# A change to a kernel

A Trainium2 kernel in Tile for eight cores. Each change is traced through the code before it is run; then its result is given, and at the end why.

## The inputs

From the reference program:

~~~python
D_MODEL = 1024
BATCH = 1
SEQ = 512
DEPTH = 1
DEC_BATCH = 1
DEC_SEQ = 256
PAST_LEN = 128
HEAD_DIM = 64
A_Q_HEADS = 8
A_KV_HEADS = 2
A_GROUP = A_Q_HEADS // A_KV_HEADS
B_WINDOWS = (128, 512, 2048)
B_DILATIONS = (1, 4, 16)
B_N_GROUPS = len(B_WINDOWS)
B_HEADS_PER_GROUP = 4
B_HEADS = B_N_GROUPS * B_HEADS_PER_GROUP
D_FF = 4 * D_MODEL
GRID_W = 64
AXIAL_THETA = 10000.0
PARTIAL_THETA = 500000.0
PARTIAL_ROPE_DIM = HEAD_DIM // 4
Q_BLOCK = 128
EPS = 1e-6
A_Q_W = A_Q_HEADS * HEAD_DIM
A_KV_W = A_KV_HEADS * HEAD_DIM
B_W = B_HEADS * HEAD_DIM
B_OUT_W = B_HEADS_PER_GROUP * HEAD_DIM
IN_SPLITS = (A_Q_W, A_KV_W, A_KV_W, B_W, B_W, B_W, D_MODEL, D_MODEL)
IN_W = sum(IN_SPLITS)
kernel_name = "hybrid_axial_gqa_dilated_encoder"
_drawn_inputs = setup_float32
def setup_float32(seed: int = 0) -> dict:
    key = jax.random.key(0)
    ks = jax.random.split(key, 13)
    f32 = jnp.float32
    def w(k, shape, fan_in):
        return jax.random.normal(k, shape, f32) * (fan_in ** -0.5)
    def gain(k, shape):
        return 1.0 + 0.02 * jax.random.normal(k, shape, f32)
    return {
        "x_prompt": jax.random.normal(ks[0], (BATCH, SEQ, D_MODEL), f32),
        "x_sample": jax.random.normal(ks[1], (DEC_BATCH, DEC_SEQ, D_MODEL), f32),
        "w_in": w(ks[2], (DEPTH, D_MODEL, IN_W), D_MODEL),
        "w_a_out": w(ks[3], (DEPTH, A_Q_W, D_MODEL), A_Q_W),
        "w_b_out": w(ks[4], (DEPTH, B_OUT_W, D_MODEL), B_OUT_W),
        "w_out": w(ks[5], (DEPTH, D_MODEL, D_MODEL), D_MODEL),
        "g_mix": gain(ks[6], (DEPTH, D_MODEL)),
        "q_gain": gain(ks[7], (DEPTH, HEAD_DIM)),
        "k_gain": gain(ks[8], (DEPTH, HEAD_DIM)),
        "g_mlp": gain(ks[9], (DEPTH, D_MODEL)),
        "w_up": w(ks[10], (DEPTH, D_MODEL, D_FF), D_MODEL),
        "w_down": w(ks[11], (DEPTH, D_FF, D_MODEL), D_FF),
        "g_final": gain(ks[12], (D_MODEL,)),
    }
def setup_float32(seed=0):
    import zlib
    import numpy as np
    out = dict(_drawn_inputs(seed))
    spreads = {}
    factors = {'g_mix': 8.0, 'q_gain': 8.0, 'k_gain': 8.0, 'g_mlp': 9.121, 'g_final': 8.251}
    for name, (base, spread) in spreads.items():
        noise = np.random.default_rng([zlib.crc32(name.encode()), seed]).standard_normal(out[name].shape)
        drawn = base * np.exp(spread * noise) if base else spread * noise
        out[name] = __import__('jax').numpy.asarray(drawn.astype(out[name].dtype))
    for name, factor in factors.items():
        out[name] = (out[name] * factor).astype(out[name].dtype)
    return out
def setup_inputs():
    return {k: jnp.asarray(v).astype(jnp.bfloat16) for k, v in setup_float32(0).items()}
~~~

## The kernel

This version passes the check below. Parts that the changes do not touch are left out, as marked.

~~~python
import numpy as np
import ml_dtypes
import concourse.bass as bass
import concourse.tile as tile
from concourse import mybir
G8 = [list(range(8))]
BF = mybir.dt.bfloat16
F16 = mybir.dt.float16
F32 = mybir.dt.float32
ALU = mybir.AluOpType
AF = mybir.ActivationFunctionType
AX = mybir.AxisListType
EPS = 1e-6
NEG = -1.0e30
OWN = (0, 1, 4)
OTH = (2, 3, 5)
# ... lines 17 to 19 left out
def _tile_pos(tau, h):
    p = np.arange(128)
    hh = h if tau in OWN else 1 - h
# ... lines 23 to 25 left out
def _tables():
    tab = np.zeros((2, 128, 6, 160), np.float16)
    fa = 10000.0 ** (-(np.arange(16) * 2.0) / 32)
    fb = 500000.0 ** (-(np.arange(8) * 2.0) / 16)
    for h in range(2):
        for i, tau in enumerate(OWN + OTH):
# ... lines 32 to 35 left out
            ang = np.concatenate([ar, ar, ac, ac], 1)
            ab = np.concatenate([ab, ab], 1)
            tab[h, :, i] = np.concatenate([np.cos(ang), np.sin(ang), np.cos(ab), np.sin(ab)], 1)
    return tab
def _masks():
    m = np.zeros((2, 128, 16, 128), np.float32)
    def win(q, k, half, dil):
        d = q[:, None] - k[None, :]
        return (np.abs(d) <= half) & (d % dil == 0)
    for h in range(2):
        oks = []
        for tau in OWN:
            q = _tile_pos(tau, h)
            kts = (0, 1, 2, 3) if tau < 4 else (4, 5)
            oks += [win(q, _tile_pos(kt, h), 64, 1) for kt in kts]
            oks += [win(q, q, 256, 4), win(q, q, 1024, 16)]
# ... lines 52 to 67 stand in the diff
    j = pid_s & 3
    h = (pid_s >> 2) & 1
    oh = 1 - h
    j1 = (pid_s >> 1) & 1
    j0 = pid_s & 1
    h_act = (nc.scalar.partition_id() >> 2) & 1
    h_dve = (nc.vector.partition_id() >> 2) & 1
    eye = np.eye(128, dtype=np.float32)
    tab_d = nc.inline_tensor(_tables(), name="rope_tab")
    msk_d = nc.inline_tensor(_masks(), name="att_mask")
    idb_d = nc.inline_tensor(eye.astype(ml_dtypes.bfloat16), name="ident_b")
    idh_d = nc.inline_tensor(eye.astype(np.float16), name="ident_h")
    sel_d = nc.inline_tensor(_sel(), name="sel_c")
    pair_d = nc.inline_tensor(_pair(), name="pair_c")
    w_in = ins["w_in"][0]
    xp = ins["x_prompt"][0]
    xs = ins["x_sample"][0]
    with tc.sbuf_pool(name="sb", bufs=1) as sb, tc.psum_pool(name="pt", bufs=2) as pt, tc.psum_pool(name="pm", bufs=3) as pm, \
            tc.sbuf_pool(name="wk", bufs=2) as wk, tc.sbuf_pool(name="ov", bufs=1) as ovl:
        def T(shape, dt, name):
            return sb.tile(shape, dt, name=name)
        def O(shape, dt, name, offset):
            return ovl.tile(shape, dt, name=name, offset=offset)
        def MM():
            return pm.tile([128, 2, 512], F32, name="mm")
        ident = T([128, 128], BF, "ident")
        identh = T([128, 128], F16, "identh")
        masks = T([128, 16, 128], BF, "masks")
        tab = T([128, 6, 160], F16, "tab")
# ... lines 97 to 116 stand in the diff
        wg = T([128, 8, 256], BF, "wg")
        wgs = T([128, 8, 256], F16, "wgs")
        wa = T([128, 4, 1024], BF, "wa")
        wb = T([128, 2, 1024], BF, "wb")
        wo = T([128, 8, 1024], BF, "wo")
        wu = T([128, 8, 512], BF, "wu")
        wd = T([128, 4, 1024], BF, "wd")
        xp4 = xp.rearrange("(a f) d -> f a d", f=4)
        xs4 = xs.rearrange("(a f) d -> f a d", f=4)
        S = nc.sync
        def ld_x(tau):
            hh = h if tau in OWN else oh
            if tau >= 4:
                for c1 in range(2):
                    S.dma_start(out=x_t[tau][c1 * 64:(c1 + 1) * 64, :], in_=xs4[bass.ds(2 * hh + c1, 1)].rearrange("o a d -> (o a) d"))
# ... lines 132 to 161 stand in the diff
        S.dma_start(out=x_own[0:64, :], in_=xo_src.rearrange("b f a d -> (b f a) d"))
        xo_src = xs.rearrange("(b a f) d -> b f a d", b=2, f=4)[bass.ds(j0, 1)][:, bass.ds(2 * h + j1, 1)]
        S.dma_start(out=x_own[64:96, :], in_=xo_src.rearrange("b f a d -> (b f a) d"))
        S.dma_start(out=gmlp[:], in_=ins["g_mlp"][0].rearrange("(k p) -> p k", p=128))
        wov = ins["w_out"][0].rearrange("(k p) c -> p k c", p=128)
        for c in range(2):
            S.dma_start(out=wo[:, 4 * c:4 * c + 4, :], in_=wov[:, 4 * c:4 * c + 4, :])
# ... lines 169 to 193 stand in the diff
        def xpose(tau):
            i = (OWN + OTH).index(tau)
            tp = pt.tile([128, 8, 128], BF, name="tp")
            for k in range(8):
                nc.tensor.transpose(tp[:, k, :], x_t[tau][:, k * 128:(k + 1) * 128], ident[:])
            if i % 2:
                nc.scalar.activation(xT[:, :, tau, :], tp[:], AF.Copy)
            else:
# ... lines 202 to 317 stand in the diff
            tau = OWN[i]
            k0, nk = (0, 4) if i < 2 else (4, 2)
            w = nk * 128
            nb = nk + 2
            msk = masks[:, 6 * i:6 * i + nb, :]
            sa = MM()
            for hd in range(2):
                nc.tensor.matmul(sa[:, hd, 0:w], QX[0:64, i, hd, :], KT[0:64, k0:k0 + nk, :].rearrange("p t c -> p (t c)"), start=True, stop=True)
            nma = wk.tile([128, 2], F32, name="nma")
            nc.vector.tensor_reduce(nma[:], sa[:, :, 0:w], axis=AX.X, op=ALU.max, negate=True)
            dg = wk.tile([128, 2, 128], BF, name="dg")
            for hd in range(2):
                nc.vector.tensor_scalar(dg[:, hd, :], ident[:], nma[:, hd:hd + 1], None, ALU.mult)
            sbt = MM()
            sf = sbt[:].rearrange("p a b -> p (a b)")
            nc.tensor.matmul(sf[:, 0:w], ident[:], msk[:, 0:nk, :].rearrange("p t c -> p (t c)"), start=True, stop=False, skip_group_check=True)
            nc.tensor.matmul(sf[:, 0:w], QX[64:128, i, 0, :], KT[64:128, k0:k0 + nk, :].rearrange("p t c -> p (t c)"), start=False, stop=True, skip_group_check=True)
            for g in range(2):
                c0 = w + 128 * g
                nc.tensor.matmul(sf[:, c0:c0 + 128], ident[:], msk[:, nk + g, :], start=True, stop=False, skip_group_check=True)
# ... lines 338 to 341 left out
            nc.vector.tensor_scalar(mk[:, 0:nb, :], msk, nmb[:], None, ALU.add)
            st = MM()
            for b in range(nk // 2):
                nc.tensor.matmul(st[:, b, :], onesb[:], dg[:].rearrange("p a c -> p (a c)").unsqueeze(1).to_broadcast([128, 2, 256]), start=True, stop=False, skip_group_check=True)
                for e in range(2):
                    nc.tensor.matmul(st[:, b, e * 256:e * 256 + 256], KT[0:64, k0 + 2 * b + e, :], QX[0:64, i, 0:2, :].rearrange("p a c -> p (a c)"), start=False, stop=e == 1, skip_group_check=True)
            PA = wk.tile([128, 4, 2, 128], BF, name="PA")
            nc.scalar.activation(PA[:, 0:nk].rearrange("p a b c -> p (a b c)"), st[:].rearrange("p a b -> p (a b)")[:, 0:nk * 256], AF.Exp, scale=0.125)
            st2 = MM()
            s2 = st2[:].rearrange("p a b -> p (a b)")
            for b in range(nb):
                if b < nk:
                    kap, qap = KT[64:128, k0 + b, :], QX[64:128, i, 0, :]
                else:
                    kap, qap = QX[64:128, i, 3 + b - nk, :], QX[64:128, i, 1 + b - nk, :]
                nc.tensor.matmul(s2[:, b * 128:b * 128 + 128], mk[:, b, :], ident[:], start=True, stop=False, skip_group_check=True)
                nc.tensor.matmul(s2[:, b * 128:b * 128 + 128], kap, qap, start=False, stop=True, skip_group_check=True)
            PB = wk.tile([128, 6, 128], BF, name="PB")
            nc.scalar.activation(PB[:, 0:nb].rearrange("p a c -> p (a c)"), s2[:, 0:nb * 128], AF.Exp, scale=0.125)
# ... lines 361 to 369 stand in the diff
            nc.vector.reciprocal(rd[:], ov[:, :, 64:65].rearrange("p a o -> p (a o)"))
            on = wk.tile([128, 3, 64], BF, name="on")
            nc.vector.scalar_tensor_tensor(on[:], ov[:, :, 0:64], 0.5, rd[:].unsqueeze(2).to_broadcast([128, 3, 64]), ALU.mult, ALU.mult)
            to = pt.tile([128, 8, 128], BF, name="tp")
            nc.tensor.transpose(to[:, 0, :], on[:, 0:2, :].rearrange("p a d -> p (a d)"), ident[:])
            nc.tensor.transpose(to[0:64, 1, :], on[:, 2, :], ident[:])
            ns, f0, fw = (2, 0, 64) if i < 2 else (4, 64, 32)
            for sd, src, P in ((sendA, to[:, 0, :], 128), (sendB, to[0:64, 1, :], 64)):
                for dup in range(2):
                    b0 = 4 * dup + (2 * i if i < 2 else 0)
                    dst = sd[:, b0:b0 + ns, f0:f0 + fw]
                    sv = src.rearrange("p (s f) -> p s f", f=fw)
                    if dup:
# ... lines 383 to 390 stand in the diff
            (rs,) = cc.sems
            n1 = cc.remote_dma_broadcast_einops(recvA[:], sendA[:], remote_sem=rs, rearrange="R p S f -> S p R f")
            n2 = cc.remote_dma_broadcast_einops(recvB[:], sendB[:], remote_sem=rs, rearrange="R p S f -> S p R f")
            cc.wait_inc(rs, n1 + n2, acquire=[recvA[:], recvB[:]])
        oA = T([128, 4, 96], BF, "oA")
        oB = T([128, 2, 96], BF, "oB")
        nc.vector.tensor_copy(oA[:], recvA[:, bass.ds(4 * h_dve, 4), :])
        rB = recvB[:].rearrange("p (a b) f -> p a b f", b=2)
        for e in range(2):
            nc.vector.tensor_copy(oB[64 * e:64 * e + 64], rB[:, bass.ds(2 * h_dve, 2), e, :])
        mixT = T([128, 8, 96], BF, "mixT")
        for b in range(2):
            yab = MM()
            for mm in range(4):
                m = 4 * b + mm
                for k in range(4):
                    nc.tensor.matmul(yab[:, 0, mm * 96:mm * 96 + 96], wa[:, k, m * 128:(m + 1) * 128], oA[:, k, :], start=k == 0, stop=k == 3)
            for mm in range(4):
# ... lines 409 to 416 stand in the diff
        x1g = T([128, 8, 96], BF, "x1g")
# ... lines 418 to 429 stand in the diff
                cc.wait_inc(cc.sems[b], n1, acquire=[x1F[b][:]])
        xn = MM()
        x1x = O([96, 4, 257], F32, "x1x", 19456)
        s1 = wk.tile([96, 1], F32, name="s1")
        for n in range(2):
            for k in range(8):
                nc.tensor.matmul(xn[0:96, n, :], mixT[:, k, :], wo[:, k, n * 512:(n + 1) * 512], start=k == 0, stop=False)
            nc.tensor.matmul(xn[0:96, n, :], ident[0:96, 0:96], x_own[:, n * 512:(n + 1) * 512], start=False, stop=True)
        nc.scalar.activation(x1x[:, :, 0:256], xn[0:96].rearrange("p a (b c) -> p (a b) c", c=256), AF.Copy)
        junk = wk.tile([128, 1024], BF, name="junk")
        nc.scalar.activation(junk[0:96], xn[0:96].rearrange("p a b -> p (a b)"), AF.Square, accum_out=s1[:])
        ms = wk.tile([96, 1], F32, name="ms")
        nc.vector.tensor_scalar(ms[:], s1[:], 1.0 / 1024, EPS, ALU.mult, ALU.add)
# ... lines 443 to 462 stand in the diff
            nc.vector.tensor_tensor(uP[:, m].rearrange("p t r a -> p r t a"), rl[:].rearrange("p (r t a) -> p r t a", t=4, a=16), up[m // 2][:, m % 2, :].rearrange("p (r t a) -> p r t a", t=4, a=16), ALU.mult)
        for m2 in range(2):
            rl = wk.tile([128, 512], F32, name="rl")
            nc.scalar.activation(rl[:], up[2][:, m2, :], AF.Relu)
# ... lines 467 to 514 stand in the diff
~~~

## The check

Each version is built for the chip and then run in the instruction-level simulator with its race detector on. The run must end, and the outputs must be finite and agree with the reference within bounds. A version can fail by a data race, a semaphore race, a deadlock, NaN or inf, wrong values, a read of memory that it has not written, or a refusal by the build. The simulator fills memory that was never written with NaN and refuses most reads of bytes that still belong to an earlier tile. Tile gives a tile its slot at its first write; tiles of one tag take their slots in the order in which the code first writes them, while other ready work may be reordered; a deadlock over slots is found when the kernel is built.

## Change 1, to the kernel above

~~~diff
--- before.py
+++ after.py
@@ -52,16 +52,14 @@
         m[h] = np.where(np.stack(oks, 1), 0.0, NEG)
     return m.astype(ml_dtypes.bfloat16)
 def _sel():
-    s = np.zeros((128, 4, 64), np.float32)
+    s = np.zeros((128, 2, 32), np.float32)
     for p in range(128):
-        for t in range(4):
+        for t in range(2):
             s[p, t, 16 * t + p % 16] = 1.0
     return s.astype(ml_dtypes.bfloat16)
 def _pair():
     p = np.arange(128)
-    a = (p[:, None] % 64 == p[None] % 64)
-    b = (p[:, None] % 32 == p[None] % 32)
-    return np.stack([a, b], 1).astype(np.float32)
+    return (p[:, None] % 32 == p[None] % 32).astype(np.float32)
 def kernel(tc, ins, outs):
     nc = tc.nc
     pid_s = nc.sync.partition_id()
@@ -97,20 +95,16 @@
         gmix = T([128, 8], BF, "gmix")
         gmlp = T([128, 8], BF, "gmlp")
         qkg = T([128, 3, 64], BF, "qkg")
-        sel = T([128, 4, 64], BF, "sel")
-        pair = T([128, 2, 128], F32, "pair")
-        gfP = T([128, 512], BF, "gfP")
-        gfS = T([128, 256], BF, "gfS")
+        sel = T([128, 2, 32], BF, "sel")
+        pair = T([128, 128], F32, "pair")
+        gf = T([128, 256], BF, "gf")
         wq = O([128, 8, 832], BF, "wq", 0)
         wqs = O([128, 8, 832], F16, "wqs", 13312)
         x_t = [O([128, 1024], BF, f"x{i}", 26624 + 2048 * i) for i in range(6)]
         xT = O([128, 8, 6, 128], BF, "xT", 38912)
-        ysP = O([128, 4, 1024], BF, "ysP", 0)
-        ysS = O([128, 2, 1024], BF, "ysS", 8192)
-        yrP = O([128, 4, 1024], BF, "yrP", 26624)
-        yrS = O([128, 2, 1024], BF, "yrS", 34816)
-        finP = O([128, 8, 512], BF, "finP", 38912)
-        finS = O([128, 8, 256], BF, "finS", 47104)
+        ys = [O([128, 2, 1024], BF, f"ys{g}", 4096 * g) for g in range(3)]
+        yr = [O([128, 2, 1024], BF, f"yr{g}", 26624 + 4096 * g) for g in range(3)]
+        fin = [O([128, 8, 256], BF, f"fin{g}", 38912 + 4096 * g) for g in range(3)]
         uP = O([128, 4, 4, 8, 16], BF, "uP", 13312)
         uS = O([128, 4, 2, 8, 16], BF, "uS", 17408)
         x_own = T([96, 1024], BF, "x_own")
@@ -132,30 +126,37 @@
             else:
                 S.dma_start(out=x_t[tau][:], in_=xp4[bass.ds(2 * hh + tau % 2, 1)].rearrange("o a d -> (o a) d"))
         wv = w_in.rearrange("(k p) c -> p k c", p=128)
+        wv4 = w_in.rearrange("(k p) (g c) -> p k g c", p=128, c=256)
         def ld_w(k0, k1):
             def seg(slot, n, col):
                 S.dma_start(out=wq[:, k0:k1, 64 * slot:64 * slot + n], in_=wv[:, k0:k1, bass.ds(col, n)])
-            seg(2, 128, 128 * j)
-            seg(4, 64, 512 + 64 * j1)
-            seg(5, 64, 640 + 64 * j1)
-            for slot, base in ((6, 2304), (0, 2304 + 256), (1, 2304 + 512), (7, 1536), (8, 1536 + 256), (9, 1536 + 512), (10, 768), (11, 768 + 256), (12, 768 + 512)):
-                seg(slot, 64, base + 64 * j)
+            def seg3(slot, g0, g1):
+                for k in range(k0, k1):
+                    S.dma_start(out=wq[:, k, 64 * slot:64 * (slot + g1 - g0)].rearrange("p (g c) -> p g c", c=64), in_=wv4[:, k, g0:g1, bass.ds(64 * j, 64)])
+            seg(0, 128, 128 * j)
+            seg(2, 64, 512 + 64 * j1)
+            seg(3, 64, 640 + 64 * j1)
+            seg(4, 64, 2304 + 64 * j)
+            seg3(5, 6, 9)
+            seg3(8, 3, 6)
+            seg3(11, 10, 12)
         nc.scalar.dma_start(out=ident[:], in_=idb_d[:, :])
         nc.scalar.dma_start(out=gmix[:], in_=ins["g_mix"][0].rearrange("(k p) -> p k", p=128))
         nc.scalar.dma_start(out=identh[:], in_=idh_d[:, :])
         ld_x(0)
+        ld_w(0, 2)
         ld_x(1)
-        ld_w(0, 4)
+        ld_w(2, 5)
         ld_x(4)
-        ld_w(4, 8)
+        ld_w(5, 8)
+        S.dma_start(out=tab[:], in_=tab_d[bass.ds(h, 1)].rearrange("o p t c -> (o p) t c"))
+        for i, g in enumerate(("q_gain", "q_gain", "k_gain")):
+            nc.scalar.dma_start(out=qkg[:, i, :], in_=ins[g][0].partition_broadcast(128))
         for tau in OTH:
             ld_x(tau)
+        S.dma_start(out=masks[:], in_=msk_d[bass.ds(h, 1)].rearrange("o p t c -> (o p) t c"))
         S.dma_start(out=wg[:, :, 0:128], in_=wv[:, :, bass.ds(3072 + 128 * pid_s, 128)])
         S.dma_start(out=wg[:, :, 128:256], in_=wv[:, :, bass.ds(4096 + 128 * pid_s, 128)])
-        S.dma_start(out=tab[:], in_=tab_d[bass.ds(h, 1)].rearrange("o p t c -> (o p) t c"))
-        for i, g in enumerate(("q_gain", "q_gain", "k_gain")):
-            S.dma_start(out=qkg[:, i, :], in_=ins[g][0].partition_broadcast(128))
-        S.dma_start(out=masks[:], in_=msk_d[bass.ds(h, 1)].rearrange("o p t c -> (o p) t c"))
         S.dma_start(out=wa[:], in_=ins["w_a_out"][0].rearrange("(k p) c -> p k c", p=128))
         S.dma_start(out=wb[:], in_=ins["w_b_out"][0].rearrange("(k p) c -> p k c", p=128))
         xo_src = xp.rearrange("(b a f) d -> b f a d", b=2, f=4)[bass.ds(j0, 1)][:, bass.ds(2 * h + j1, 1)]
@@ -169,25 +170,23 @@
         S.dma_start(out=wu[:], in_=ins["w_up"][0].rearrange("(k p) c -> p k c", p=128))
         S.dma_start(out=wd[:], in_=ins["w_down"][0].rearrange("(k p) c -> p k c", p=128))
         S.dma_start(out=sel[:], in_=sel_d[:, :, :])
-        S.dma_start(out=pair[:], in_=pair_d[:, :, :])
-        for c in range(2):
-            S.dma_start(out=gfP[c * 64:c * 64 + 64, :], in_=ins["g_final"][c * 512:c * 512 + 512].partition_broadcast(64))
+        S.dma_start(out=pair[:], in_=pair_d[:, :])
         for c in range(4):
-            S.dma_start(out=gfS[c * 32:c * 32 + 32, :], in_=ins["g_final"][c * 256:c * 256 + 256].partition_broadcast(32))
+            S.dma_start(out=gf[c * 32:c * 32 + 32, :], in_=ins["g_final"][c * 256:c * 256 + 256].partition_broadcast(32))
         mhalf = T([128, 16], F32, "mhalf")
         nc.gpsimd.memset(mhalf[:], -0.5)
         onesb = T([128, 128], BF, "onesb")
         nc.gpsimd.memset(onesb[:], 1.0)
-        onesf = T([128, 128], F32, "onesf")
-        nc.gpsimd.memset(onesf[:], 1.0)
-        V = T([128, 6, 4, 65], BF, "V")
-        nc.gpsimd.memset(V[:, :, :, 64:65], 1.0)
+        zf = T([128, 3, 13, 66], F16, "zf")
+        nc.gpsimd.memset(zf[:, :, :, 64:65], 1.0)
+        zx = T([128, 3, 4, 66], F16, "zx")
+        nc.gpsimd.memset(zx[:, :, :, 64:65], 1.0)
         KT = T([128, 6, 128], F16, "KT")
         QX = T([128, 3, 5, 128], F16, "QX")
         def rstd(ss, n, P, scale, name):
             t = wk.tile([P, n], F32, name=name + "_m")
             nc.vector.tensor_scalar(t[:], ss, scale, EPS, ALU.mult, ALU.add)
-            r = T([P, n], F32, name + "_r")
+            r = wk.tile([P, n], F32, name=name + "_r")
             nc.gpsimd.tensor_tensor(r[:], t[:], mhalf[0:P, 0:n], ALU.pow)
             return r
         ssq = T([128, 6], F32, "ssq")
@@ -202,116 +201,107 @@
                 nc.vector.tensor_copy(xT[:, :, tau, :], tp[:])
             junk = wk.tile([128, 1024], BF, name="junk")
             nc.scalar.activation(junk[:], x_t[tau][:], AF.Square, accum_out=ssq[:, i:i + 1])
-        for tau in OWN:
-            xpose(tau)
+        def scale_w(k0, k1):
+            for k in range(k0, k1):
+                nc.vector.tensor_scalar(wqs[:, k, :], wq[:, k, :], gmix[:, k:k + 1], None, ALU.mult)
+        zo = [MM() for _ in range(3)]
+        def qkv(i, k0, k1):
+            for k in range(k0, k1):
+                nc.tensor.matmul(zo[i][:, 0, 0:384], xT[:, k, OWN[i], :], wqs[:, k, 0:384], start=k == 0, stop=k == 7)
+                nc.tensor.matmul(zo[i][:, 1, 0:448], xT[:, k, OWN[i], :], wqs[:, k, 384:832], start=k == 0, stop=k == 7)
+        xpose(0)
+        scale_w(0, 2)
+        qkv(0, 0, 2)
+        xpose(1)
+        qkv(1, 0, 2)
+        scale_w(2, 5)
+        qkv(0, 2, 5)
+        qkv(1, 2, 5)
+        xpose(4)
+        qkv(2, 0, 5)
         r_own = rstd(ssq[:, 0:3], 3, 128, 1.0 / 1024, "rown")
-        for k in range(8):
-            nc.vector.tensor_scalar(wqs[:, k, :], wq[:, k, :], gmix[:, k:k + 1], None, ALU.mult)
-        qko = T([128, 3, 9, 64], F16, "qko")
-        qkx = T([128, 3, 2, 64], F16, "qkx")
-        def rope_norm(z_a, z_b, dst_a, dst_b, nh, nb, ti, name):
-            n = 3 * nh
-            zr_ = z_a.rearrange("p t a d -> p (t a) d")
-            sq4 = wk.tile([128, 3, nh, 64], F32, name="sq" + name, bufs=1)
-            sq = sq4[:].rearrange("p t a d -> p (t a) d")
-            nc.vector.tensor_tensor(sq, zr_, zr_, ALU.mult)
-            s3 = wk.tile([128, n], F32, name="s3" + name)
-            nc.vector.tensor_reduce(s3[:], sq, axis=AX.X, op=ALU.add)
-            rq = rstd(s3[:], n, 128, 1.0 / 64, "rq" + name)
-            zg = wk.tile([128, 3, nh, 64], F32, name="zg" + name, bufs=1)
-            nc.gpsimd.tensor_tensor(zg[:], z_a, qkg[:, 3 - nh:3, :].unsqueeze(1).to_broadcast([128, 3, nh, 64]), ALU.mult)
-            qn = zg
-            nc.vector.tensor_tensor(qn[:].rearrange("p t a d -> p (t a) d"), zg[:].rearrange("p t a d -> p (t a) d"), rq[:].unsqueeze(2).to_broadcast([128, n, 64]), ALU.mult)
-            t1 = wk.tile([128, 3, nh, 64], F32, name="sq" + name, bufs=1)
-            t2 = wk.tile([128, 3, nh, 64], F32, name="t2" + name, bufs=1)
-            nc.vector.tensor_tensor(t1[:], qn[:], tab[:, ti:ti + 3, 0:64].unsqueeze(2).to_broadcast([128, 3, nh, 64]), ALU.mult)
-            nc.vector.tensor_tensor(t2[:], qn[:], tab[:, ti:ti + 3, 64:128].unsqueeze(2).to_broadcast([128, 3, nh, 64]), ALU.mult)
-            def hv(ap, half, w):
-                return ap.rearrange("p t a (b s e) -> p t (a b) s e", s=2, e=w)[:, :, :, half, :]
-            nc.vector.tensor_tensor(hv(dst_a, 0, 16), hv(t1[:], 0, 16), hv(t2[:], 1, 16), ALU.subtract)
-            nc.vector.tensor_tensor(hv(dst_a, 1, 16), hv(t1[:], 1, 16), hv(t2[:], 0, 16), ALU.add)
-            u1 = wk.tile([128, 3, nb, 16], F32, name="u1" + name, bufs=1)
-            u2 = wk.tile([128, 3, nb, 16], F32, name="u2" + name, bufs=1)
-            nc.vector.tensor_tensor(u1[:], z_b, tab[:, ti:ti + 3, 128:144].unsqueeze(2).to_broadcast([128, 3, nb, 16]), ALU.mult)
-            nc.vector.tensor_tensor(u2[:], z_b, tab[:, ti:ti + 3, 144:160].unsqueeze(2).to_broadcast([128, 3, nb, 16]), ALU.mult)
-            nc.vector.tensor_tensor(dst_b[:, :, :, 0:8], u1[:, :, :, 0:8], u2[:, :, :, 8:16], ALU.subtract)
-            nc.vector.tensor_tensor(dst_b[:, :, :, 8:16], u1[:, :, :, 8:16], u2[:, :, :, 0:8], ALU.add)
-        zo = [MM() for _ in range(3)]
-        for kh in range(2):
-            for i, tau in enumerate(OWN):
-                for k in range(4 * kh, 4 * kh + 4):
-                    nc.tensor.matmul(zo[i][:, 0, 0:448], xT[:, k, tau, :], wqs[:, k, 0:448], start=k == 0, stop=k == 7)
-                    nc.tensor.matmul(zo[i][:, 1, 0:384], xT[:, k, tau, :], wqs[:, k, 448:832], start=k == 0, stop=k == 7)
-        zao = wk.tile([128, 3, 3, 64], F32, name="zao", bufs=1)
-        zbo = wk.tile([128, 3, 6, 16], F32, name="zbo", bufs=1)
-        for i, tau in enumerate(OWN):
-            z0, r = zo[i], r_own[:, i:i + 1]
-            h0 = z0[:, 0, 0:448].rearrange("p (a d) -> p a d", d=64)
-            h1 = z0[:, 1, 0:384].rearrange("p (a d) -> p a d", d=64)
-            nc.scalar.activation(zao[:, i], h0[:, 2:5, :], AF.Copy, scale=r)
-            nc.scalar.activation(zbo[:, i], h1[:, :, 0:16], AF.Copy, scale=r)
-            nc.scalar.activation(qko[:, i, 3:9, 16:64], h1[:, :, 16:64], AF.Copy, scale=r)
-            nc.vector.tensor_scalar(V[:, tau, 0:2, 0:64], h0[:, 0:2, :], r, None, ALU.mult)
-            nc.vector.tensor_scalar(V[:, tau, 2:4, 0:64], h0[:, 5:7, :], r, None, ALU.mult)
+        scale_w(5, 8)
+        tg_o = T([128, 3, 2, 3, 64], F16, "tg_o")
+        tg_x = T([128, 3, 2, 64], F16, "tg_x")
+        tcs = tab[:, :, 0:128].rearrange("p t (s d) -> p t s d", d=64)
+        for i in range(3):
+            nc.gpsimd.tensor_tensor(tg_o[:, i], tcs[:, i].unsqueeze(2).to_broadcast([128, 2, 3, 64]), qkg[:].unsqueeze(1).to_broadcast([128, 2, 3, 64]), ALU.mult)
+        for i in range(3):
+            nc.gpsimd.tensor_tensor(tg_x[:, i], tcs[:, 3 + i], qkg[:, 2:3, :].to_broadcast([128, 2, 64]), ALU.mult)
+        def lohi(ap, s, e):
+            return ap.rearrange("p a (b s e) -> p (a b) s e", s=2, e=e)[:, :, s, :]
+        def rope_own(i):
+            tau = OWN[i]
+            z, r = zo[i], r_own[:, i:i + 1]
+            zi = zf[:, i]
+            nc.vector.tensor_scalar(zi[:, 0:6, 0:64], z[:, 0, 0:384].rearrange("p (a d) -> p a d", d=64), r, None, ALU.mult)
+            nc.scalar.activation(zi[:, 6:13, 0:64], z[:, 1, 0:448].rearrange("p (a d) -> p a d", d=64), AF.Copy, scale=r)
+            sq = wk.tile([128, 3, 64], F32, name="sq")
+            nc.vector.tensor_tensor(sq[:], zi[:, 0:3, 0:64], zi[:, 0:3, 0:64], ALU.mult)
+            s3 = wk.tile([128, 3], F32, name="s3")
+            nc.vector.tensor_reduce(s3[:], sq[:], axis=AX.X, op=ALU.add)
+            rq = rstd(s3[:], 3, 128, 1.0 / 64, "rq")
+            t12 = wk.tile([128, 2, 3, 64], F16, name="t12")
+            nc.vector.tensor_tensor(t12[:], zi[:, 0:3, 0:64].unsqueeze(1).to_broadcast([128, 2, 3, 64]), tg_o[:, i], ALU.mult)
+            c = wk.tile([128, 3, 64], F16, name="c")
+            nc.vector.tensor_tensor(lohi(c[:], 0, 16), lohi(t12[:, 0], 0, 16), lohi(t12[:, 1], 1, 16), ALU.subtract)
+            nc.vector.tensor_tensor(lohi(c[:], 1, 16), lohi(t12[:, 0], 1, 16), lohi(t12[:, 1], 0, 16), ALU.add)
+            u12 = wk.tile([128, 2, 6, 16], F16, name="u12")
+            tb = tab[:, i, 128:160].rearrange("p (s d) -> p s d", s=2)
+            nc.vector.tensor_tensor(u12[:], zi[:, 5:11, 0:16].unsqueeze(1).to_broadcast([128, 2, 6, 16]), tb.unsqueeze(2).to_broadcast([128, 2, 6, 16]), ALU.mult)
+            nc.vector.tensor_tensor(zi[:, 5:11, 0:8], u12[:, 0, :, 0:8], u12[:, 1, :, 8:16], ALU.subtract)
+            nc.vector.tensor_tensor(zi[:, 5:11, 8:16], u12[:, 0, :, 8:16], u12[:, 1, :, 0:8], ALU.add)
+            qn = wk.tile([128, 3, 64], F16, name="qn")
+            nc.vector.tensor_tensor(qn[:], c[:], rq[:].unsqueeze(2).to_broadcast([128, 3, 64]), ALU.mult)
+            tq = pt.tile([128, 8, 128], F16, name="tp")
+            for n, sl in enumerate((5, 8, 9, 10, 6, 7)):
+                nc.tensor.transpose(tq[64:128, n, :], zi[:, sl, 0:64], identh[:])
+            for n, sl in enumerate((2, 0, 1)):
+                nc.tensor.transpose(tq[0:64, n, :], qn[:, sl, :], identh[:])
+            nc.vector.tensor_copy(KT[:, tau, :], tq[:, 0, :])
+            nc.scalar.activation(QX[64:128, i, 2:5], tq[64:128, 3:6, :], AF.Copy)
+            nc.vector.tensor_copy(QX[:, i, 0:2], tq[:, 1:3, :])
+        for i in range(3):
+            qkv(i, 5, 8)
+            rope_own(i)
         for tau in OTH:
             xpose(tau)
         r_oth = rstd(ssq[:, 3:6], 3, 128, 1.0 / 1024, "roth")
-        rope_norm(zao[:], zbo[:], qko[:, :, 0:3, :], qko[:, :, 3:9, :], 3, 6, 0, "o")
-        zax = wk.tile([128, 3, 1, 64], F32, name="zax", bufs=1)
-        zbx = wk.tile([128, 3, 1, 16], F32, name="zbx", bufs=1)
         zz = [MM(), MM()]
         for i, tau in enumerate(OTH):
             z0 = zz[i // 2][:, i % 2, 0:256]
             for k in range(8):
-                nc.tensor.matmul(z0, xT[:, k, tau, :], wqs[:, k, 256:512], start=k == 0, stop=k == 7)
-            r = r_oth[:, i:i + 1]
-            hh = z0.rearrange("p (a d) -> p a d", d=64)
-            nc.scalar.activation(zax[:, i, 0, :], hh[:, 0, :], AF.Copy, scale=r)
-            nc.scalar.activation(zbx[:, i, 0, :], hh[:, 3, 0:16], AF.Copy, scale=r)
-            nc.scalar.activation(qkx[:, i, 1, 16:64], hh[:, 3, 16:64], AF.Copy, scale=r)
-            nc.vector.tensor_scalar(V[:, tau, 2:4, 0:64], hh[:, 1:3, :], r, None, ALU.mult)
-        rope_norm(zax[:], zbx[:], qkx[:, :, 0:1, :], qkx[:, :, 1:2, :], 1, 1, 3, "x")
-        for k in range(8):
-            nc.vector.tensor_scalar(wgs[:, k, :], wg[:, k, :], gmix[:, k:k + 1], None, ALU.mult)
-        rb = MM()
-        for i, tau in enumerate(OWN + OTH):
-            r = (r_own if i < 3 else r_oth)[:, i % 3:i % 3 + 1]
-            dr = wk.tile([128, 128], F32, name="dr")
-            nc.vector.tensor_scalar(dr[:], ident[:], r, None, ALU.mult)
-            nc.tensor.matmul(rb[:, tau // 4, (tau % 4) * 128:(tau % 4) * 128 + 128], onesf[:], dr[:], start=True, stop=True)
-        rbc = T([128, 768], F32, "rbc")
-        nc.scalar.activation(rbc[:, 0:512], rb[:, 0, :], AF.Copy)
-        nc.scalar.activation(rbc[:, 512:768], rb[:, 1, 0:256], AF.Copy)
-        tgs = T([128, 8, 2, 96], BF, "tgs")
-        tgr = T([128, 8, 2, 96], BF, "tgr")
-        for m in range(2):
-            g = MM()
-            for k in range(8):
-                nc.tensor.matmul(g[:, 0, :], wgs[:, k, m * 128:m * 128 + 128], xT[:, k, 0:4, :].rearrange("p t c -> p (t c)"), start=k == 0, stop=k == 7)
-                nc.tensor.matmul(g[:, 1, 0:256], wgs[:, k, m * 128:m * 128 + 128], xT[:, k, 4:6, :].rearrange("p t c -> p (t c)"), start=k == 0, stop=k == 7)
-            zr = wk.tile([128, 8, 96], F32, name="zr")
-            nc.vector.tensor_tensor(zr[:, :, 0:64], g[:, 0, :].rearrange("p (s f) -> p s f", f=64), rbc[:, 0:512].rearrange("p (s f) -> p s f", f=64), ALU.mult)
-            nc.vector.tensor_tensor(zr[:, :, 64:96], g[:, 1, 0:256].rearrange("p (s f) -> p s f", f=32), rbc[:, 512:768].rearrange("p (s f) -> p s f", f=32), ALU.mult)
-            nc.scalar.activation(tgs[:, bass.ds(4 * h_act, 4), m, :], zr[:, 0:4, :], AF.Tanh, scale=0.5)
-            nc.scalar.activation(tgs[:, bass.ds(4 - 4 * h_act, 4), m, :], zr[:, 4:8, :], AF.Tanh, scale=0.5)
-        with tc.collective(replica_groups=G8, shared_outs=[tgr[:]], sems=1, stream="g") as cc:
-            (rs,) = cc.sems
-            n1 = cc.remote_dma_broadcast_einops(tgr[:].rearrange("p s m f -> p s (m f)"), tgs[:].rearrange("p s m f -> p s (m f)"), remote_sem=rs, rearrange="R p S f -> S p R f")
-            cc.wait_inc(rs, n1, acquire=[tgr[:]])
-        for i, tau in enumerate(OWN):
-            tq = pt.tile([128, 8, 128], F16, name="tp")
-            for n, sl in enumerate((2, 0, 1)):
-                nc.tensor.transpose(tq[0:64, n, :], qko[:, i, sl, :], identh[:])
-            for n, sl in enumerate((3, 6, 7, 8, 4, 5)):
-                nc.tensor.transpose(tq[64:128, n, :], qko[:, i, sl, :], identh[:])
-            nc.scalar.activation(KT[:, tau, :], tq[:, 0, :], AF.Copy)
-            nc.vector.tensor_copy(QX[:, i, 0:2], tq[:, 1:3, :])
-            nc.vector.tensor_copy(QX[64:128, i, 2:5], tq[64:128, 3:6, :])
+                nc.tensor.matmul(z0, xT[:, k, tau, :], wqs[:, k, 128:384], start=k == 0, stop=k == 7)
+            nc.scalar.activation(zx[:, i, :, 0:64], z0.rearrange("p (a d) -> p a d", d=64), AF.Copy, scale=r_oth[:, i:i + 1])
+        sq = wk.tile([128, 3, 64], F32, name="sq")
+        nc.vector.tensor_tensor(sq[:], zx[:, :, 0, 0:64], zx[:, :, 0, 0:64], ALU.mult)
+        s3 = wk.tile([128, 3], F32, name="s3")
+        nc.vector.tensor_reduce(s3[:], sq[:], axis=AX.X, op=ALU.add)
+        rq = rstd(s3[:], 3, 128, 1.0 / 64, "rq")
+        t12 = wk.tile([128, 3, 2, 64], F16, name="t12")
+        nc.vector.tensor_tensor(t12[:], zx[:, :, 0:1, 0:64].to_broadcast([128, 3, 2, 64]), tg_x[:], ALU.mult)
+        c = wk.tile([128, 3, 64], F16, name="c")
+        def hv(ap, s):
+            return ap.rearrange("p t (b s e) -> p t b s e", s=2, e=16)[:, :, :, s, :]
+        nc.vector.tensor_tensor(hv(c[:], 0), hv(t12[:, :, 0], 0), hv(t12[:, :, 1], 1), ALU.subtract)
+        nc.vector.tensor_tensor(hv(c[:], 1), hv(t12[:, :, 0], 1), hv(t12[:, :, 1], 0), ALU.add)
+        u12 = wk.tile([128, 3, 2, 16], F16, name="u12")
+        nc.vector.tensor_tensor(u12[:], zx[:, :, 3:4, 0:16].to_broadcast([128, 3, 2, 16]), tab[:, 3:6, 128:160].rearrange("p t (s d) -> p t s d", s=2), ALU.mult)
+        nc.vector.tensor_tensor(zx[:, :, 3, 0:8], u12[:, :, 0, 0:8], u12[:, :, 1, 8:16], ALU.subtract)
+        nc.vector.tensor_tensor(zx[:, :, 3, 8:16], u12[:, :, 0, 8:16], u12[:, :, 1, 0:8], ALU.add)
+        qn = wk.tile([128, 3, 64], F16, name="qn")
+        nc.vector.tensor_tensor(qn[:], c[:], rq[:].unsqueeze(2).to_broadcast([128, 3, 64]), ALU.mult)
         tq = pt.tile([128, 8, 128], F16, name="tp")
-        for i, tau in enumerate(OTH):
-            nc.tensor.transpose(tq[:, i, :], qkx[:, i, :, :], identh[:])
-        nc.scalar.activation(KT[:, 2:4, :], tq[:, 0:2, :], AF.Copy)
+        for i in range(3):
+            nc.tensor.transpose(tq[64:128, i, :], zx[:, i, 3, 0:64], identh[:])
+        for i in range(3):
+            nc.tensor.transpose(tq[0:64, i, :], qn[:, i, :], identh[:])
+        nc.vector.tensor_copy(KT[:, 2:4, :], tq[:, 0:2, :])
         nc.scalar.activation(KT[:, 5, :], tq[:, 2, :], AF.Copy)
+        def val(tau, which):
+            if tau in OWN:
+                return zf[:, OWN.index(tau), (3, 4, 11, 12)[which], 0:65]
+            return zx[:, OTH.index(tau), 1 + which, 0:65]
         sendA = T([128, 8, 96], BF, "sendA")
         sendB = T([64, 8, 96], BF, "sendB")
         def attn(i):
@@ -361,9 +351,9 @@
             o = pt.tile([128, 512], F32, name="tp")
             for hd in range(2):
                 for b in range(nk):
-                    nc.tensor.matmul(o[:, hd * 65:hd * 65 + 65], PA[:, b, hd, :], V[:, k0 + b, 2, :], start=b == 0, stop=b == nk - 1)
+                    nc.tensor.matmul(o[:, hd * 65:hd * 65 + 65], PA[:, b, hd, :], val(k0 + b, 0), start=b == 0, stop=b == nk - 1)
             for b in range(nb):
-                vap = V[:, k0 + b, 3, :] if b < nk else V[:, tau, b - nk, :]
+                vap = val(k0 + b, 1) if b < nk else val(tau, 2 + b - nk)
                 nc.tensor.matmul(o[:, 130:195], PB[:, b, :], vap, start=b == 0, stop=b == nb - 1)
             ov = o[:, 0:195].rearrange("p (a d) -> p a d", d=65)
             rd = wk.tile([128, 3], F32, name="rd")
@@ -383,8 +373,42 @@
                         nc.scalar.activation(dst, sv, AF.Copy)
                     else:
                         nc.vector.tensor_copy(dst, sv)
-        for i in range(3):
-            attn(i)
+        for k in range(8):
+            nc.gpsimd.tensor_scalar(wgs[:, k, :], wg[:, k, :], gmix[:, k:k + 1], None, ALU.mult)
+        rbc = T([128, 768], F32, "rbc")
+        tgs = T([128, 8, 2, 96], BF, "tgs")
+        tgr = T([128, 8, 2, 96], BF, "tgr")
+        def gate_r():
+            rb = MM()
+            for i, tau in enumerate(OWN + OTH):
+                r = (r_own if i < 3 else r_oth)[:, i % 3:i % 3 + 1]
+                dh = wk.tile([128, 2, 128], BF, name="dh")
+                nc.vector.tensor_scalar(dh[:, 0], ident[:], r, None, ALU.mult)
+                nc.vector.scalar_tensor_tensor(dh[:, 1], ident[:], r, dh[:, 0], ALU.mult, ALU.subtract)
+                for e in range(2):
+                    nc.tensor.matmul(rb[:, tau // 4, (tau % 4) * 128:(tau % 4) * 128 + 128], onesb[:], dh[:, e], start=e == 0, stop=e == 1)
+            nc.scalar.activation(rbc[:, 0:512], rb[:, 0, :], AF.Copy)
+            nc.scalar.activation(rbc[:, 512:768], rb[:, 1, 0:256], AF.Copy)
+        def gate(m):
+            g = MM()
+            for k in range(8):
+                nc.tensor.matmul(g[:, 0, :], wgs[:, k, m * 128:m * 128 + 128], xT[:, k, 0:4, :].rearrange("p t c -> p (t c)"), start=k == 0, stop=k == 7)
+                nc.tensor.matmul(g[:, 1, 0:256], wgs[:, k, m * 128:m * 128 + 128], xT[:, k, 4:6, :].rearrange("p t c -> p (t c)"), start=k == 0, stop=k == 7)
+            zr = wk.tile([128, 8, 96], F32, name="zr")
+            nc.vector.tensor_tensor(zr[:, :, 0:64], g[:, 0, :].rearrange("p (s f) -> p s f", f=64), rbc[:, 0:512].rearrange("p (s f) -> p s f", f=64), ALU.mult)
+            nc.vector.tensor_tensor(zr[:, :, 64:96], g[:, 1, 0:256].rearrange("p (s f) -> p s f", f=32), rbc[:, 512:768].rearrange("p (s f) -> p s f", f=32), ALU.mult)
+            nc.scalar.activation(tgs[:, bass.ds(4 * h_act, 4), m, :], zr[:, 0:4, :], AF.Tanh, scale=0.5)
+            nc.scalar.activation(tgs[:, bass.ds(4 - 4 * h_act, 4), m, :], zr[:, 4:8, :], AF.Tanh, scale=0.5)
+        attn(0)
+        gate_r()
+        gate(0)
+        attn(1)
+        gate(1)
+        attn(2)
+        with tc.collective(replica_groups=G8, shared_outs=[tgr[:]], sems=1, stream="g") as cc:
+            (rs,) = cc.sems
+            n1 = cc.remote_dma_broadcast_einops(tgr[:].rearrange("p s m f -> p s (m f)"), tgs[:].rearrange("p s m f -> p s (m f)"), remote_sem=rs, rearrange="R p S f -> S p R f")
+            cc.wait_inc(rs, n1, acquire=[tgr[:]])
         recvA = T([128, 8, 96], BF, "recvA")
         recvB = T([64, 8, 96], BF, "recvB")
         with tc.collective(replica_groups=G8, shared_outs=[recvA[:], recvB[:]], sems=1, stream="a") as cc:
@@ -409,8 +433,8 @@
                 m = 4 * b + mm
                 for k in range(2):
                     nc.tensor.matmul(yab[:, 1, mm * 96:mm * 96 + 96], wb[:, k, m * 128:(m + 1) * 128], oB[:, k, :], start=k == 0, stop=k == 1)
-            ma = wk.tile([128, 4, 96], F32, name="ma", bufs=1)
-            mb = wk.tile([128, 4, 96], F32, name="mb", bufs=1)
+            ma = wk.tile([128, 4, 96], F16, name="ma")
+            mb = wk.tile([128, 4, 96], F16, name="mb")
             nc.vector.scalar_tensor_tensor(ma[:], tgr[:, 4 * b:4 * b + 4, 0, :], 1.0, yab[:, 0, 0:384].rearrange("p (a b) -> p a b", b=96), ALU.add, ALU.mult)
             nc.vector.scalar_tensor_tensor(mb[:], tgr[:, 4 * b:4 * b + 4, 1, :], 1.0, yab[:, 1, 0:384].rearrange("p (a b) -> p a b", b=96), ALU.add, ALU.mult)
             nc.vector.tensor_tensor(mixT[:, 4 * b:4 * b + 4, :], ma[:], mb[:], ALU.add)
@@ -418,12 +442,18 @@
         x1F = [O([128, 8, 4, 96], BF, f"x1F{b}", 26624 + 6144 * b) for b in range(2)]
         xo = MM()
         with tc.collective(replica_groups=G8, shared_outs=[x1F[0][:], x1F[1][:]], sems=2, stream="x") as cc:
-            for b in range(2):
+            def xop(b, kh):
                 for mm in range(4):
                     m = 4 * b + mm
-                    for k in range(8):
-                        nc.tensor.matmul(xo[:, b, mm * 96:mm * 96 + 96], wo[:, k, m * 128:(m + 1) * 128], mixT[:, k, :], start=k == 0, stop=False)
-                    nc.tensor.matmul(xo[:, b, mm * 96:mm * 96 + 96], x_own[:, m * 128:(m + 1) * 128], ident[0:96, 0:96], start=False, stop=True)
+                    dst = xo[:, b, mm * 96:mm * 96 + 96]
+                    for k in range(4 * kh, 4 * kh + 4):
+                        nc.tensor.matmul(dst, wo[:, k, m * 128:(m + 1) * 128], mixT[:, k, :], start=mm == 0 and k == 0, stop=False, skip_group_check=True)
+                    if kh:
+                        nc.tensor.matmul(dst, x_own[:, m * 128:(m + 1) * 128], ident[0:96, 0:96], start=False, stop=mm == 3, skip_group_check=True)
+            xop(0, 0)
+            xop(1, 0)
+            for b in range(2):
+                xop(b, 1)
                 nc.vector.tensor_tensor(x1g[:, 4 * b:4 * b + 4, :], xo[:, b, 0:384].rearrange("p (a b) -> p a b", b=96), gmlp[:, 4 * b:4 * b + 4].unsqueeze(2).to_broadcast([128, 4, 96]), ALU.mult)
                 n1 = cc.remote_dma_broadcast_einops(x1F[b][:], x1g[:, 4 * b:4 * b + 4, :], remote_sem=cc.sems[b], repeat="R p k f -> S p R k f")
             for b in range(2):
@@ -443,20 +473,28 @@
         r2 = wk.tile([96, 1], F32, name="r2")
         nc.vector.reciprocal(r2[:], ms[:])
         nc.vector.tensor_copy(x1x[:, :, 256:257], r2[:].unsqueeze(1).to_broadcast([96, 4, 1]))
-        x1P = O([128, 2, 257], F32, "x1P", 23584)
-        x1S = T([128, 257], F32, "x1S")
-        for c in range(2):
-            S.dma_start(out=x1P[c * 64:c * 64 + 64], in_=x1x[0:64, 2 * c:2 * c + 2, :])
+        x1G = T([128, 3, 257], F32, "x1G")
         for c in range(4):
-            S.dma_start(out=x1S[c * 32:c * 32 + 32], in_=x1x[64:96, c, :])
+            for g in range(3):
+                S.dma_start(out=x1G[c * 32:c * 32 + 32, g, :], in_=x1x[32 * g:32 * g + 32, c, :])
         up = [MM() for _ in range(3)]
-        for b in range(2):
-            for kk in range(4):
-                k = 4 * b + kk
-                for m in range(4):
-                    lw = wu[:, k, m * 128:(m + 1) * 128]
-                    nc.tensor.matmul(up[m // 2][:, m % 2, :].rearrange("p (r f) -> p r f", f=64), lw, x1F[b][:, :, kk, 0:64], start=k == 0, stop=k == 7, skip_group_check=True)
-                    nc.tensor.matmul(up[2][:, m // 2, (m % 2) * 256:(m % 2) * 256 + 256].rearrange("p (r f) -> p r f", f=32), lw, x1F[b][:, :, kk, 64:96], start=k == 0 and m % 2 == 0, stop=k == 7, skip_group_check=True)
+        def up_p(b, kk, m):
+            k = 4 * b + kk
+            nc.tensor.matmul(up[m // 2][:, m % 2, :].rearrange("p (r f) -> p r f", f=64), wu[:, k, m * 128:(m + 1) * 128], x1F[b][:, :, kk, 0:64], start=k == 0, stop=k == 7, skip_group_check=True)
+        def up_s(b, kk, m):
+            k = 4 * b + kk
+            nc.tensor.matmul(up[2][:, m // 2, (m % 2) * 256:(m % 2) * 256 + 256].rearrange("p (r f) -> p r f", f=32), wu[:, k, m * 128:(m + 1) * 128], x1F[b][:, :, kk, 64:96], start=k == 0 and m % 2 == 0, stop=k == 7, skip_group_check=True)
+        with tc.manual_schedule(engines={mybir.EngineType.PE}):
+            for m in range(4):
+                for kk in range(4):
+                    up_p(0, kk, m)
+                    up_s(0, kk, m)
+            for m in range(4):
+                for kk in range(4):
+                    up_p(1, kk, m)
+            for m in range(4):
+                for kk in range(4):
+                    up_s(1, kk, m)
         for m in range(4):
             rl = wk.tile([128, 512], F32, name="rl")
             nc.scalar.activation(rl[:], up[m // 2][:, m % 2, :], AF.Relu)
@@ -467,48 +505,49 @@
             for e in range(2):
                 c0 = 256 * e
                 nc.vector.tensor_tensor(uS[:, 2 * m2 + e].rearrange("p t r a -> p r t a"), rl[:, c0:c0 + 256].rearrange("p (r t a) -> p r t a", t=2, a=16), up[2][:, m2, c0:c0 + 256].rearrange("p (r t a) -> p r t a", t=2, a=16), ALU.mult)
-        def down(u, ys, nt):
-            for t in range(nt):
+        def down(g):
+            u, t0 = ((uP, 0), (uP, 2), (uS, 0))[g]
+            for t in range(2):
                 dn = MM()
-                for k in range(4):
-                    for n in range(2):
-                        nc.tensor.matmul(dn[:, n, :], u[:, k, t].rearrange("p r a -> p (r a)"), wd[:, k, n * 512:(n + 1) * 512], start=k == 0, stop=k == 3)
-                nc.scalar.activation(ys[:, t, 0:512], dn[:, 0, :], AF.Copy)
-                nc.vector.tensor_copy(ys[:, t, 512:1024], dn[:, 1, :])
-        def exch(ys, yr, stream):
-            with tc.collective(replica_groups=G8, shared_outs=[yr[:]], sems=1, stream=stream) as cc:
-                n1 = cc.remote_dma_broadcast_einops(yr[:], ys[:], remote_sem=cc.sems[0], rearrange="R (S a) t f -> S (R a) t f")
-                cc.wait_inc(cc.sems[0], n1, acquire=[yr[:]])
-        def finish(yr, nt, rows, x1, r2c, gf, fin, pr, stream):
-            nch = 128 // rows
-            w = 1024 // nch
+                for n in range(2):
+                    for k in range(4):
+                        nc.tensor.matmul(dn[:, n, :], u[:, k, t0 + t].rearrange("p r a -> p (r a)"), wd[:, k, n * 512:(n + 1) * 512], start=k == 0, stop=k == 3)
+                nc.scalar.activation(ys[g][:, t, 0:512], dn[:, 0, :], AF.Copy)
+                nc.vector.tensor_copy(ys[g][:, t, 512:1024], dn[:, 1, :])
+        def exch(g):
+            with tc.collective(replica_groups=G8, shared_outs=[yr[g][:]], sems=1, stream=f"y{g}") as cc:
+                n1 = cc.remote_dma_broadcast_einops(yr[g][:], ys[g][:], remote_sem=cc.sems[0], rearrange="R (S a) t f -> S (R a) t f")
+                cc.wait_inc(cc.sems[0], n1, acquire=[yr[g][:]])
+        ov0 = outs[0][0].rearrange("(b g a f) (c d) -> g b c a f d", b=2, g=2, f=4, c=4)
+        ov1 = outs[1][0].rearrange("(b a f) (c d) -> b c a f d", b=2, f=4, c=4)
+        def finish(g):
             yn = pt.tile([128, 512], F32, name="tp")
-            for t in range(nt):
-                for c in range(nch):
-                    nc.tensor.matmul(yn[c * rows:(c + 1) * rows, 0:w], sel[:, t, 0:rows], yr[:, t, c * w:(c + 1) * w], start=t == 0, stop=t == nt - 1, skip_group_check=True)
-            f = wk.tile([128, 512], F32, name="f", bufs=1)
-            ynv = yn[:, 0:w].rearrange("p (a b) -> p a b", b=256)
-            nc.vector.scalar_tensor_tensor(f[:, 0:w].rearrange("p (a b) -> p a b", b=256), ynv, r2c, x1, ALU.mult, ALU.add)
+            for t in range(2):
+                for c in range(4):
+                    nc.tensor.matmul(yn[c * 32:(c + 1) * 32, 0:256], sel[:, t, :], yr[g][:, t, c * 256:(c + 1) * 256], start=t == 0, stop=t == 1, skip_group_check=True)
+            f = wk.tile([128, 256], F32, name="f")
+            nc.vector.scalar_tensor_tensor(f[:], yn[:, 0:256], x1G[:, g, 256:257], x1G[:, g, 0:256], ALU.mult, ALU.add)
             s2 = wk.tile([128, 1], F32, name="s2")
             junk = wk.tile([128, 1024], BF, name="junk")
-            nc.scalar.activation(junk[:, 0:w], f[:, 0:w], AF.Square, accum_out=s2[:])
+            nc.scalar.activation(junk[:, 0:256], f[:], AF.Square, accum_out=s2[:])
             sp = pt.tile([128, 512], F32, name="tp")
-            nc.tensor.matmul(sp[:, 0:1], pair[:, pr, :], s2[:], start=True, stop=True)
-            rf = rstd(sp[:, 0:1], 1, 128, 1.0 / 1024, "rf%d" % pr)
-            fo = T([128, w], BF, "fo%d" % pr)
-            nc.vector.scalar_tensor_tensor(fo[:], f[:, 0:w], rf[:], gf[:], ALU.mult, ALU.mult)
-            with tc.collective(replica_groups=G8, shared_outs=[fin[:]], sems=1, stream=stream) as cc:
-                n1 = cc.remote_dma_broadcast_einops(fin[:], fo[:], remote_sem=cc.sems[0], repeat="R p f -> S p R f")
-                cc.wait_inc(cc.sems[0], n1, acquire=[fin[:]])
-            ov_ = outs[pr][0].rearrange("(b a f) (c d) -> c a f b d", b=2, f=4, c=nch)
-            for c in range(nch):
-                eng = nc.sync if c % 2 == 0 else nc.scalar
-                fv = fin[c * rows:(c + 1) * rows].rearrange("p (f b) d -> p f b d", b=2)
-                for ff in range(4):
-                    eng.dma_start(out=ov_[c][:, ff], in_=fv[:, ff])
-        down(uP, ysP, 4)
-        exch(ysP, yrP, "yp")
-        down(uS, ysS, 2)
-        exch(ysS, yrS, "ys")
-        finish(yrP, 4, 64, x1P[:, :, 0:256], x1P[:, 0, 256:257], gfP, finP, 0, "fp")
-        finish(yrS, 2, 32, x1S[:, 0:256].unsqueeze(1), x1S[:, 256:257], gfS, finS, 1, "fs")
+            nc.tensor.matmul(sp[:, 0:1], pair[:], s2[:], start=True, stop=True)
+            rf = rstd(sp[:, 0:1], 1, 128, 1.0 / 1024, "rf")
+            fo = wk.tile([128, 256], BF, name="fo")
+            nc.vector.scalar_tensor_tensor(fo[:], f[:], rf[:], gf[:], ALU.mult, ALU.mult)
+            with tc.collective(replica_groups=G8, shared_outs=[fin[g][:]], sems=1, stream=f"f{g}") as cc:
+                n1 = cc.remote_dma_broadcast_einops(fin[g][:], fo[:], remote_sem=cc.sems[0], repeat="R p f -> S p R f")
+                cc.wait_inc(cc.sems[0], n1, acquire=[fin[g][:]])
+            ovg = ov0[g] if g < 2 else ov1
+            for b in range(2):
+                eng = nc.sync if b == 0 else nc.scalar
+                eng.dma_start(out=ovg[b], in_=fin[g][:].rearrange("p (f b) d -> p f b d", b=2)[:, :, b])
+        down(0)
+        exch(0)
+        down(1)
+        exch(1)
+        finish(0)
+        down(2)
+        exch(2)
+        finish(1)
+        finish(2)
~~~

### Trace

1. Diff, in order:
   - `_sel` becomes [128,2,32] and `_pair` [128,128].
   - `pair` is cut to one matrix, `gfP`/`gfS` become one `gf`, and `ys`/`yr`/`fin` are regrouped in threes.
   - The slots of `wq` are reordered, `seg3` loads through `wv4`, and the loads are reordered.
   - `zf`/`zx` replace `V`, `qko` and `qkx`. `rstd` takes its result from `wk`.
   - QKV is staged by k, and rope is done per own tile in F16.
   - Attention takes values through `val`. The gates move between the attention calls, with `dh` in BF and `wgs` on gpsimd.
   - `ma`/`mb` become F16. `xop` splits the k loop. `x1G` replaces `x1P`/`x1S`.
   - The up loop is reordered under `manual_schedule`. `down`/`exch`/`finish` run per group, with new output DMAs.

2. Weight slots. The input splits start at 0 (A q), 512 (A k), 640 (A v), 768 (B q), 1536 (B k), 2304 (B v). `seg3(5, 6, 9)` reads from 1536, 1792, 2048: B k in slots 5 to 7. `seg3(8, 3, 6)` reads B q into 8 to 10. `seg3(11, 10, 12)` reads 2560 and 2816: B v groups 1 and 2. Slots 0,1 are A q, 2 A k, 3 A v, 4 B v group 0. IN_W is 5120 = 20·256, so `wv4` divides. All 13 slots are filled for k 0..7 by (0,2), (2,5), (5,8).

3. Do readers agree? `wqs[:, k, 0:384]` is slots 0..5 and `384:832` is 6..12, matching `zi[:, 0:6]` and `zi[:, 6:13]`. For OTH, `128:384` is slots 2..5: A k, A v, B v0, B k0. `val` uses 3, 4, 11, 12 for own and 1, 2 for others: the same quantities. Column 64 of `zf` and `zx` is set to 1.0 by the memsets, and `0:65` never touches column 65. Agreed.

4. PSUM for QKV. Three `zo` tiles take the three `mm` slots, two banks each. Bank 0 gets k=0 with start and k=7 with stop, bank 1 likewise; no bank is shared by two open groups. `zz[0]` needs `zo[0]` released, which follows `rope_own(0)`; that waits only for `qkv(0,5,8)` and `r_own`, neither of which needs another `mm` slot. No cycle.

5. Rope. `tcs` puts cos at s=0 and sin at s=1. `c` low is cos·low minus sin·high, high is cos·high plus sin·low, as before; gain is folded in by `tg_o`, where `qkg` is q, q, k, matching slots 0, 1, 2. Normalisation by `rq` comes after, and is linear. `u12` is complete before `zi[:, 5:11, 0:8]` is overwritten, since both writes read `u12`. Transpose order (5, 8, 9, 10, 6, 7) gives k0, q0, q1, q2, k1, k2; `QX` 2..4 holds q2, k1, k2 as `attn` reads. Both halves of `tq[:, 0:3]` are written before `KT` and `QX[:, i, 0:2]` are copied. F16 range: z stays in the tens and gain is near 8, so products stay in the hundreds. No overflow.

6. `wk` reuse. `r_own` has tag `rown_r`, allocated once, so its late reading in `gate_r` is safe. `rq_r`, `sq`, `s3`, `t12`, `c`, `u12`, `qn` rotate over two slots with readers inside their own call. The differing shapes of `t12` are 768 bytes each; `u12` takes the maximum. The slots are handed over by tile release.

7. Gates. `dh[:, 0]` is the rounded diagonal and `dh[:, 1]` the remainder, summed in fp32 by two matmuls with start then stop. Later starts clear bits of finished columns only, and the Trainium skill's PSUM page says that data is not cleared. `wgs` on gpsimd reads and writes SBUF only. The BF scalar column on that engine: the Trainium skill does not say it is refused.

8. `xop`. Bank b: mm=0,k=0 starts and clears the bank's bits; mm=1,k=0 finds its columns clear and overwrites. The kh=0 half ends at k=3; kh=1 adds k=4..7 and `x_own`. `xop(1,0)` is in the other bank. Nothing restarts bank 0 in between. Could mm=1 run ahead of mm=0? Both need the same `mixT` and `wo` pieces, and they are queued in order on TensorE.

9. Up. For m=0, `up_s` starts bank 0 of `up[2]`; m=1, kk=0 has no start and overwrites columns 256..511. m=2 starts bank 1. `up_p` has one bank per m. The b=1 passes add, and k=7 stops. First writes go `up[0]`, `up[2]`, `up[1]`; their slots come free from `yab`, `xo` and `xn`, whose readers do not wait on the up matmuls. No cycle.

10. Overlay bytes. `ys` 0..12288; `uP` 13312..17408; `uS` to 19456; `x1x` 19456..23568; `yr` 26624..38912 over `x1F`; `fin` 38912..51200 over `xT`. `x1F` is fully read before `uP` exists, hence before a core's own send. Can a peer write `yr` early? `shared_outs=[yr[g][:]]` names it to the collective, as for the old `yrP` over `x1F`; the collective's insides are not printed.

11. Finish. `yr[g]` row is 16R+a and `sel[p, t, 16t + p%16]` sums over R into row 16t+a, 0..31, at partition 32c. `x1G[c*32..., g]` takes `x1x` rows 32g..32g+31: same rows, same channel quarter. `pair` sums over equal p%32, the four quarters. `gf` has quarter c on partitions 32c. Each quadrant of `yn` gets its own start at t=0.

12. Output. R = 4h+2j1+j0 = 2f+b, matching "(f b)". Token is 256b + 4(32g+a) + f, matching "(b g a f)". Is the shape legal? `ovg[b]` is [4,32,4,256] and the source [128,4,256]: 131072 elements each, in the same order (c a), f, d. The DRAM side cannot merge c with a. The removed code issued matched three-dim pieces, and `seg3` loops over k. Whether the builder balances four dims against three is not stated by the Trainium skill; the partition side is walked by dim 0 alone, so nothing shown forbids it. Open, but no fault shown.

13. Space: `V`, `qko`, `qkx`, `onesf` and many fp32 work tiles go; `zf`, `zx`, `tg_o`, `x1G` come. Net growth is not evident.

14. Weighing: slots, accumulation bits, rows and output indices all agree. The riskiest new access is the output store of step 12; a build refusal there is the main doubt, with equal element counts and matching order speaking for it. For the new PSUM sharing, `start=mm == 0 and k == 0` closes it. The forecast is a pass.

Verdict before the run: it passes the check (chance of passing: 66 in 100).

### Result

The version passed the check.

## Why change 1 passed

A near version deadlocked:

~~~text
concourse.bass_interp.DeadlockException: Deadlock detected!
Tile yr0_137 (needed by I-1142, InstRemoteDMABroadcastHostgenTriggerAnt from kernel.py::518) is waiting for a slot of tag 'offset=26624 bytes=4096 bufs=1 align_bytes=32' of pool 'ov' (bufs=1); live tiles on the bytes of that tag's free slots: x1G_1016.
If tiles on the same bytes must be live at the same time, give one of them other bytes, for example with offset= or a larger ring window.
Core 0, ins I-1144, InstRemoteDMABroadcastHostgenTriggerAnt from kernel.py::519 deadlocked waiting for instruction I-1142, InstRemoteDMABroadcastHostgenTriggerAnt from kernel.py::518 to complete in instruction I-1144
[cut]
~~~

From that version to this one:

~~~diff
--- before.py
+++ after.py
@@ -474,5 +474,5 @@
         nc.vector.reciprocal(r2[:], ms[:])
         nc.vector.tensor_copy(x1x[:, :, 256:257], r2[:].unsqueeze(1).to_broadcast([96, 4, 1]))
-        x1G = O([128, 3, 257], F32, "x1G", 23584)
+        x1G = T([128, 3, 257], F32, "x1G")
         for c in range(4):
             for g in range(3):
~~~

The place most easily broken is where `x1G` lives. Its row is 3·257·4 = 3084 bytes. Its loads are written before the up matmuls, and it is read by every `finish(g)`, as `x1G[:, g, 256:257]` and `x1G[:, g, 0:256]`, so it stays live until `finish(2)`.

The near version wrote `x1G = O([128, 3, 257], F32, "x1G", 23584)`, giving bytes 23584 to 26668. `yr[0]` begins at 26624, so 44 bytes overlap. The receive into `yr[0]` then needs `x1G` released. That release comes only after `finish(2)`, and already `finish(0)` needs both `x1G` and the `yr[0]` that `exch(0)` delivers. The wait is a cycle. The message names it: `yr0_137` waits for the slot at offset 26624, and the live tile on those bytes is `x1G_1016`.

The passing version writes `x1G = T([128, 3, 257], F32, "x1G")`, which takes its bytes from pool `sb`, away from the `ov` overlay, so the cycle has no first link. The removed `x1P` at the same offset was 2·257·4 = 2056 bytes and ended at 25640, short of 26624.

The deciding rule comes from the message: tiles on the same bytes cannot be live at once. The lifetimes and offsets come from the code.

The trace in hindsight. The forecast was right, but no step tested the deciding risk. Step 10 added up the overlay without asking what could sit between `x1x`'s end at 23568 and 26624, and steps 11 and 13 mention `x1G` without its lifetime or pool.

Step 10 is false in "x1F is fully read before `uP` exists": the first `uP` slice needs only the m=0 `up_p` matmuls, while `up_s(1, ...)` still has `x1F[1]` to read. What its conclusion about the core's own send needs can stand: as the message shows for `yr0`, a send waits for the slot of its `yr`, so this core's reads of the `x1F` bytes under that slot are over by then.

The pass settles the store of step 12 and the gpsimd scaling of step 7 for the build and simulator. Step 10's early peer write rested on unprinted insides; the detector reported nothing, and the chip was not run.

To carry over. When a fixed-offset overlay tile grows or gains later readers, add offset and size in bytes and compare the end with the next tile's start; if they overlap, check that none of its readers or writers depends on that next tile.
